# A change to a kernel

A Trainium2 kernel in Tile for eight cores. Each change is traced through the code before it is run; then its result is given, and at the end why.

## The inputs

From the reference program:

~~~python
D_MODEL = 1024
BATCH = 1
SEQ = 2048
DEPTH = 1
N_META = 16
RWKV_WIDTH = D_MODEL // 2
HEAD_DIM = 64
RWKV_HEADS = RWKV_WIDTH // HEAD_DIM
W_LORA = 64
A_LORA = 64
G_LORA = 128
RWKV_PROJ = 3 * RWKV_WIDTH + W_LORA + A_LORA + G_LORA
RWKV_SPLITS = [RWKV_WIDTH, 2 * RWKV_WIDTH, 3 * RWKV_WIDTH, 3 * RWKV_WIDTH + W_LORA, 3 * RWKV_WIDTH + W_LORA + A_LORA]
GN_EPS = 64e-5
S5_WIDTH = D_MODEL // 2
S5_GROUP = 16
S5_GROUPS = S5_WIDTH // S5_GROUP
S5_STATE = 64
N_BRANCH = 2
PROJ_WIDTH = RWKV_PROJ + S5_WIDTH + N_BRANCH * D_MODEL
D_FF = 2816
CONV_W = 3
RMS_EPS = 1e-6
kernel_name = "rwkv7_s5_gated_hybrid_block"
~~~

The reference program's inputs, by name, type and shape, before any split over the cores:

~~~text
x: bfloat16 [1, 2048, 1024]
meta_tokens: bfloat16 [16, 1024]
norm_mix_pre: bfloat16 [1, 1024]
norm_mix_post: bfloat16 [1, 1024]
w_in: bfloat16 [1, 1024, 4352]
rwkv_shift_mu: bfloat16 [1, 1792]
rwkv_w0: bfloat16 [1, 512]
rwkv_w_up: bfloat16 [1, 64, 512]
rwkv_a0: bfloat16 [1, 512]
rwkv_a_up: bfloat16 [1, 64, 512]
rwkv_g_up: bfloat16 [1, 128, 512]
rwkv_k_k: bfloat16 [1, 512]
rwkv_k_a: bfloat16 [1, 512]
rwkv_r_k: bfloat16 [1, 8, 64]
rwkv_ln_gain: bfloat16 [1, 512]
rwkv_ln_bias: bfloat16 [1, 512]
rwkv_w_branch: bfloat16 [1, 512, 1024]
s5_lambda_re: bfloat16 [1, 32, 64]
s5_lambda_im: bfloat16 [1, 32, 64]
s5_log_dt: bfloat16 [1, 32]
s5_b_re: bfloat16 [1, 32, 64, 16]
s5_b_im: bfloat16 [1, 32, 64, 16]
s5_c_re: bfloat16 [1, 32, 16, 64]
s5_c_im: bfloat16 [1, 32, 16, 64]
s5_d: bfloat16 [1, 512]
s5_w_glu: bfloat16 [1, 512, 2048]
w_out: bfloat16 [1, 1024, 1024]
norm_ffn_pre: bfloat16 [1, 1024]
norm_ffn_post: bfloat16 [1, 1024]
ffn_w_up: bfloat16 [1, 1024, 5632]
ffn_conv_w: bfloat16 [1, 3, 2816]
ffn_conv_b: bfloat16 [1, 2816]
ffn_w_down: bfloat16 [1, 2816, 1024]
~~~

## The kernel

This version passes the check below. Parts that the changes do not touch are left out, as marked.

~~~python
import contextlib
import numpy as np
import ml_dtypes
from concourse import bass, mybir
from concourse.libnrt import PhysicalAddress, get_dma_mask_from_physical, logical_to_physical_core_id
from concourse.kernels.custom_comms.mesh import tile_mesh_allgather_device, tile_mesh_alltoall_device
F32 = mybir.dt.float32
BF = mybir.dt.bfloat16
ACT = mybir.ActivationFunctionType
OP = mybir.AluOpType
KAPPA = float(np.exp(-0.5) / 2)
NJ = 34
NC5 = 258
GROUPS = [list(range(8))]
DBG = None
def input_shard_spec():
    a = ("core_a", "core_b", "hbm")
    return {
        "s5_lambda_re": (None, a, None),
        "s5_lambda_im": (None, a, None),
        "s5_log_dt": (None, a),
        "s5_b_re": (None, a, None, None),
        "s5_b_im": (None, a, None, None),
        "s5_c_re": (None, a, None, None),
        "s5_c_im": (None, a, None, None),
        "s5_d": (None, a),
    }
def behind(tc, ins, *others):
    for o in others:
        kind = mybir.DependencyClass.NoSync if o.ins.engine == ins.ins.engine else mybir.DependencyClass.Sync
        tc.add_manual_dep(ins.ins, o.ins.name, mybir.DependencyInfo(kind, mybir.DependencyReason.DATA), reason="order")
    return ins
def chip_core(arm, rank):
    phys = logical_to_physical_core_id(arm.logical - arm.logical % 8 + rank, arm.node_id_4)
    pa = PhysicalAddress.from_phys(phys, node_id=arm.node_id_4)
    return pa, get_dma_mask_from_physical(arm.pa.phys, phys)
def exchange(tc, every, mine, stream, split=False):
    with tc.collective(replica_groups=GROUPS, shared_outs=[every], sems=1, stream=stream) as cc:
        (sem,) = cc.sems
# ... lines 40 to 107 left out
def kernel(tc, ins, outs):
    nc = tc.nc
    V, S, G, T = nc.vector, nc.scalar, nc.gpsimd, nc.tensor
# ... lines 111 to 117 left out
    with es:
        cp = es.enter_context(tc.sbuf_pool(name="const", bufs=1))
        wp = es.enter_context(tc.sbuf_pool(name="w", bufs=1))
        ap_ = es.enter_context(tc.sbuf_pool(name="act", bufs=1))
        tp = es.enter_context(tc.sbuf_pool(name="tmp", bufs=2))
# ... lines 123 to 132 left out
        dp = es.enter_context(tc.tile_pool(name="dram", bufs=1, space=bass.MemoryType.DRAM))
        es.enter_context(nc.allow_low_precision(reason="bf16"))
        def ps(dt=F32, n=512):
            return pp.tile([128, n], dt, name="ps", tag="ps", bufs=5)
        def pf(dt=F32, n=512):
            return pp.tile([128, n], dt, name="pf", tag="pf", bufs=2)
        def pg_(dt=F32, n=512):
            return pp.tile([128, n], dt, name="pg", tag="pg", bufs=1)
        def dbg(name, ap):
            if DBG is not None:
                DBG(nc, name, ap)
        x = ins["x"][0]
        xm = [n1.tile([128, 1024], BF, name="xm%d" % i) for i in range(2)]
        xb = n1.tile([17, 2, 1024], BF, name="xb")
        xh = n1.tile([17, 1024], BF, name="xh")
        idb = cp.tile([128, 128], BF, name="idb")
        tb = cp.tile([128, tab_np.shape[1]], BF, name="tb")
        st = cp.tile([128, stab_np.shape[1]], F32, name="st")
# ... lines 151 to 157 left out
        C = {n: tb[:, 128 * i:128 * i + 128] for i, n in enumerate(names)}
        SC = {n: st[:, i:i + 1] for i, n in enumerate(sn)}
        o_ = len(sn)
        PW = st[:, o_:o_ + 36]
# ... lines 162 to 164 left out
        ident = idb[:]
        w8 = {}
        def wload(name, dram_ap, nk, cols, eng=None, after=None):
            t = wp.tile([128, 4096], BF, name="w8", tag="w8", bufs=4)
            v = t[:, 0:nk * cols].rearrange("p (k c) -> p k c", k=nk)
            d = (eng or nc.sync).dma_start(out=v, in_=dram_ap.rearrange("(k p) c -> p k c", p=128))
            if after is not None:
                behind(tc, d, *after)
            w8[name] = v
            return v
        w_in = ins["w_in"][0]
        sx = s5_load_lambda(nc, ins, s5t)
        rows0 = cp.tile([128, 128], BF, name="rows0")
        rows1 = cp.tile([128, 128], BF, name="rows1")
        rows2 = cp.tile([128, 128], BF, name="rows2")
# ... lines 180 to 183 left out
        for rt_, params in ((rows0, [("gpre", "norm_mix_pre", 8, nc.scalar), ("mu", "rwkv_shift_mu", 14, nc.scalar), ("w0", "rwkv_w0", 4, nc.sync), ("a0", "rwkv_a0", 4, nc.sync)]),
                            (rows2, [("kk", "rwkv_k_k", 4, G), ("ka", "rwkv_k_a", 4, G), ("rk", "rwkv_r_k", 4, G), ("lg", "rwkv_ln_gain", 4, G), ("lb", "rwkv_ln_bias", 4, G),
                                     ("gmp", "norm_mix_post", 8, G), ("gfp", "norm_ffn_pre", 8, G)])):
            r0 = 0
# ... lines 188 to 196 left out
        ones = cp.tile([128, 128], BF, name="ones")
        V.memset(ones[:], 1.0)
        inv = cp.tile([128, 2], BF, name="inv")
        V.memset(inv[:, 0:1], 1.0 / 1024)
        V.memset(inv[:, 1:2], 2.0 / 1024)
        wup = cp.tile([128, 512], BF, name="wup")
        aup = cp.tile([128, 512], BF, name="aup")
        gup = cp.tile([128, 512], BF, name="gup")
# ... lines 205 to 207 left out
        nc.sync.dma_start(out=aup[64:128, :], in_=ins["rwkv_a_up"][0])
        wload("lora", w_in[:, 1536:1792], 8, 256)
        nc.sync.dma_start(out=jrow, in_=stab_d[:, o_ + 36:o_ + 295])
        wload("k", w_in[:, 512:1024], 8, 512)
        wload("r", w_in[:, 0:512], 8, 512)
        nc.sync.dma_start(out=tb[:], in_=tab_d[:, :])
        wload("v", w_in[:, 1024:1536], 8, 512)
        wload("u", w_in[:, 1792:2304], 8, 512)
        wload("g0", w_in[:, 2304:2816], 8, 512)
        nc.sync.dma_start(out=gup[:], in_=ins["rwkv_g_up"][0])
        nc.sync.dma_start(out=rows1[0:66, :], in_=ins["ffn_conv_w"][0].rearrange("w (t c) -> (w t) c", c=128))
        nc.sync.dma_start(out=rows1[66:88, :], in_=ins["ffn_conv_b"][0].rearrange("(t c) -> t c", c=128))
        PD = cp.tile([128, 40], F32, name="PD")
        V.memset(PD[:, 30:31], 1e-6)
        V.memset(PD[:, 31:32], 64e-5)
        eps6 = PD[:, 30:31]
        epsg = PD[:, 31:32]
        hnT = ap_.tile([128, 8, 273], BF, name="hnT")
        hT = ap_.tile([128, 8, 258], BF, name="hT")
        ss = n1.tile([128, 3], F32, name="ss")
        V.memset(ss[:], 1.0)
        wrm = n1.tile([128, 1], F32, name="wrm")
        S.activation(wrm[:], PD[:, 30:31], ACT.Sqrt)
        hns = [n1.tile([128, 1024], BF, name="hn%d" % i) for i in range(3)]
        slot = (pidv + 7) // 8
        V.tensor_copy(xh[:], xb[:, bass.ds(slot, 1), :].rearrange("p o f -> p (o f)"))
        tiles = [(xm[0], 128, 17), (xm[1], 128, 145), (xh, 17, 0)]
        V.tensor_tensor_reduce(hns[0][:], xm[0][:], xm[0][:], 1.0, 0.0, OP.mult, OP.add, accum_out=ss[:, 0:1])
        S.activation(hns[1][:], xm[1][:], ACT.Square, accum_out=ss[:, 1:2])
        S.activation(hns[2][0:17, :], xh[:], ACT.Square, accum_out=ss[0:17, 2:3])
        S.activation(ss[:], ss[:], ACT.Sqrt, bias=eps6, scale=1.0 / 1024)
        V.reciprocal(ss[:], ss[:])
        pts1 = []
# ... lines 241 to 247 left out
        P0 = cp.tile([128, 128], F32, name="P0")
        pt = pf(BF, 1024)
        T.transpose(pt[:, 0:128], rows0[:], ident)
        V.tensor_copy(P0[:, 0:30], pt[:, 0:30])
        def par(nm, i):
            return pars(nm, i, 1)
        def pars(nm, i, n):
            b, o = off[nm]
            return P0[:, 64 * b + o + i:64 * b + o + i + n]
# ... lines 257 to 260 left out
        for k in range(4, 8):
            S.activation(hnT[:, k, 145:273], pts1[1][:, 128 * k:128 * k + 128], ACT.Copy, scale=par("gpre", k))
        dbg("hnT", hnT)
        V.tensor_scalar(PD[:, 0:14], pars("mu", 0, 14), -1.0, 1.0, OP.mult, OP.add)
        V.tensor_scalar(PD[:, 14:18], pars("w0", 0, 4), 0.5, None, OP.mult)
        V.tensor_scalar(PD[:, 18:22], pars("a0", 0, 4), 0.5, None, OP.mult)
        def proj(w, m, c0=0, c1=273, ps=ps):
            pt = ps()
            for k in range(8):
                T.matmul(pt[:, 0:c1 - c0], w[:, k, 128 * m:128 * m + 128], hnT[:, k, c0:c1], start=k == 0, stop=k == 7)
            return pt
        def shift(pt, mi, out, n=272):
            q = tp.tile([128, 272], F32, name="q")
            S.activation(q[:, 0:n], pt[:, 1:1 + n], ACT.Copy, scale=PD[:, mi:mi + 1])
            V.scalar_tensor_tensor(out, pt[:, 0:n], par("mu", mi), q[:, 0:n], OP.mult, OP.add)
        zb1 = s5t.tile([128, 2], F32, name="zb1")
# ... lines 277 to 279 left out
        wa = rp.tile([128, 272], BF, name="wa")
        gd = rp.tile([128, 272], BF, name="gd")
        pt = proj(w8["lora"], 0)
        shift(pt, 12, wa[:])
        S.activation(wa[0:64, :], wa[0:64, :], ACT.Tanh)
        pt = proj(w8["lora"], 1)
# ... lines 286 to 291 left out
        SEG = [(0, 128, 0), (128, 128, 129), (256, 16, 258)]
        thw = pr.tile([128, 4, 275], F32, name="thw", tag="fA")
        G.memset(thw[:], 0.0)
        rst = pr.tile([128, 4, 275], F32, name="rst", tag="fB")
        G.memset(rst[:], 1.0)
        for (_, _, q0) in SEG:
            G.memset(rst[:, :, q0:q0 + 1], 0.0)
        tha = pr.tile([128, 4, 272], BF, name="tha")
# ... lines 300 to 308 left out
        cw = pr.tile([128, 4, 275], F32, name="cw")
        V.tensor_tensor_scan(cw.rearrange("p m t -> p (m t)"), rst.rearrange("p m t -> p (m t)"), thw.rearrange("p m t -> p (m t)"), 0.0, OP.mult, OP.add)
        Ew = pr.tile([128, 4, 275], F32, name="Ew", tag="fB")
        Ei = pr.tile([128, 4, 275], F32, name="Ei", tag="fA")
        S.activation(Ew[:], cw[:], ACT.Exp, scale=-KAPPA)
        S.activation(Ei[:], cw[:], ACT.Exp, scale=KAPPA)
        pt = pf(BF, 1024)
# ... lines 316 to 319 left out
        blk2 = cp.tile([128, 2], BF, name="blk2")
        V.tensor_copy(blk2[:], C["blk"].rearrange("p (h x) -> p h x", x=64)[:, :, 0])
        zer = cp.tile([128, 128], BF, name="zer")
        V.memset(zer[:], 0.0)
        blk2k = cp.tile([128, 4, 2], BF, name="blk2k")
        kk2 = cp.tile([128, 4], F32, name="kk2")
        V.tensor_tensor(kk2[:], pars("kk", 0, 4), pars("kk", 0, 4), OP.mult)
        V.tensor_tensor(blk2k[:], blk2.unsqueeze(1).to_broadcast([128, 4, 2]), kk2.unsqueeze(2).to_broadcast([128, 4, 2]), OP.mult)
        kr_ = pr.tile([128, 4, 272], BF, name="kr_")
        vv = rp.tile([128, 4, 272], BF, name="vv")
        rr = pr.tile([128, 4, 272], BF, name="rr")
        for m in range(4):
            shift(proj(w8["k"], m), 4 + m, kr_[:, m, :])
        kkn = pr.tile([128, 4, 272], BF, name="kkn")
        kst = ps()
        for m in range(4):
            sq = pr.tile([128, 272], BF, name="kksq", bufs=4)
# ... lines 337 to 339 left out
        nr = pr.tile([128, 24], F32, name="nr")
# ... lines 341 to 344 left out
        nrb = pr.tile([128, 24], BF, name="nrb")
# ... lines 346 to 355 left out
        kp = pr.tile([128, 4, 272], BF, name="kp")
        bb = pr.tile([128, 4, 272], BF, name="bb")
# ... lines 358 to 361 left out
        V.tensor_tensor(bb[:], tha[:], kkn[:], OP.mult)
        dbg("kkn", kkn)
        dbg("kp", kp)
        dbg("vv", vv)
        dbg("rr", rr)
        dbg("cw", cw)
        AR, BK, RT, BKH = [], [], [], []
        dec = rp.tile([128, 2, 4], F32, name="dec")
        for ci, (t0, L, q0) in enumerate(SEG):
            ar = rp.tile([128, 4, 2, L], BF, name="ar%d" % ci)
            bk = rp.tile([128, 4, 2, L], BF, name="bk%d" % ci)
# ... lines 373 to 378 left out
            rt = rp.tile([128, 4, L], BF, name="rt%d" % ci)
            G.tensor_tensor(rt[:], ar[:, :, 1, :], C["drow"][:, 0:L].unsqueeze(1).to_broadcast([128, 4, L]), OP.mult)
            RT.append(rt)
            if ci < 2:
                V.tensor_copy(dec[:, ci, :], Ew[:, :, q0 + 128])
                bh = rp.tile([128, 4, 2, 128], BF, name="bh%d" % ci)
# ... lines 385 to 387 left out
        for m in range(4):
            shift(proj(w8["v"], m), 8 + m, vv[:, m, :])
        for i, (xt, n, c0) in enumerate(tiles):
            pt = pf(BF, 1024)
            for k in range(8):
                T.transpose(pt[:, 128 * k:128 * k + n], xt[0:n, 128 * k:128 * k + 128], ident[0:n, 0:n])
            pv_ = pt.rearrange("p (k t) -> p k t", k=8)
            if i == 2:
                S.copy(hT[:, :, 0:2], pv_[:, :, 15:17])
            else:
                S.copy(hT[:, :, c0 - 15:c0 - 15 + n], pv_[:, :, 0:n])
        us = s5p.tile([128, 4, 8, NJ], BF, name="us", tag="s1")
        for m in range(4):
            pt = proj(w8["u"], m, 1, 273, pf)
            S.copy(us[:, m], pt[:, 0:272].rearrange("p (j s) -> p s j", s=8))
        u_d = dp.tile([512, 272], BF, name="u_d")
        nc.sync.dma_start(out=u_d.rearrange("(m p) x -> p m x", p=128), in_=us.rearrange("p m s j -> p m (s j)"))
        U5 = s5p.tile([128, 32, NJ], BF, name="U5", tag="s2")
        for s_ in range(8):
            nc.sync.dma_start(out=U5[16 * s_:16 * s_ + 16], in_=u_d.rearrange("(g h) (s j) -> s h g j", h=16, s=8)[s_])
        wload("g1", w_in[:, 2816:3328], 8, 512)
        wload("g2", w_in[:, 3328:3840], 8, 512)
        UA = s5p.tile([128, 8, 4, NJ], BF, name="UA", tag="s3")
        tile_mesh_alltoall_device(tc, UA.rearrange("p r g j -> p r (g j)"), U5.rearrange("p (r g) j -> p r (g j)", g=4), replica_groups=GROUPS)
        Cmat = cp.tile([128, 128], BF, name="Cmat")
        V.scalar_tensor_tensor(Cmat[:], C["blk"], -1.0 / 64, ident, OP.mult, OP.add)
        bon = rp.tile([128, 4, 258], BF, name="bon")
        rks = []
        for m in range(4):
            rk = tp.tile([128, 258], BF, name="rkp", tag="b1", bufs=4)
            V.scalar_tensor_tensor(rk[:], rr[:, m, 14:272], par("rk", m), kp[:, m, 14:272], OP.mult, OP.mult)
            rks.append(rk)
        gates = ap_.tile([128, 16, 258], BF, name="gates")
        def gate_unit(j):
            pt = proj(w8["g%d" % (j // 4)], j % 4, 15, 273, pg_)
            S.activation(gates[:, j, :], pt[:, 0:258], ACT.Sigmoid)
        def side():
            yield
            yield
            for m in range(4):
                pt = pf()
                T.matmul(pt[:, 0:258], C["blk"], rks[m][:], start=True, stop=True)
                V.tensor_tensor(bon[:, m, :], pt[:, 0:258], vv[:, m, 14:272], OP.mult)
                yield
            yield from par5
            for _ in range(12):
                yield
            for _ in s5_main(nc, tc, s5p, tp, pf, C, UA, sx, dbg):
                yield
                yield
        def fill():
            for j in range(12):
                gate_unit(j)
                if j == 3:
                    wload("g3", w_in[:, 3840:4352], 8, 512)
                if j == NB - 1:
                    yield
            wload("glu1", ins["s5_w_glu"][0][:, 1024:2048], 4, 1024)
            wload("glu0", ins["s5_w_glu"][0][:, 0:1024], 4, 1024)
            for j in range(12, 16):
                gate_unit(j)
            yield
        NB = 8
        e_pr.close()
        e_n1.close()
        e_ch = contextlib.ExitStack()
        ch = e_ch.enter_context(tc.sbuf_pool(name="chain", bufs=1, side="right", reuse_waits="tile"))
        RPT = rp.tile([128, 4, 272], BF, name="RPT")
        YL = rp.tile([128, 4, 272], F32, name="YL")
        EX = rp.tile([128, 4, 128], BF, name="EX")
        gg = rp.tile([128, 4, 258], BF, name="gg")
        PHI = [None, rp.tile([128, 4, 128], BF, name="phi1"), rp.tile([128, 4, 128], BF, name="phi2")]
        PSI = [None, rp.tile([128, 4, 128], BF, name="psi1"), rp.tile([128, 4, 128], BF, name="psi2")]
        def solve(ci, L, heads, tt, tn, res):
            H = len(heads)
            W = H * L
            Nb = ch.tile([128, H, L], BF, name="Nb" + tn)
            for e in sorted({e for e, _ in heads}):
                hs = [(i, p) for i, (ee, p) in enumerate(heads) if ee == e]
                sl = slice(64 * e, 64 * e + 64)
                if L == 128:
                    for i, p in hs:
                        pt = ps()
                        T.matmul(pt[:, 0:256], BK[ci][sl, p, 0, :], AR[ci][sl, p].rearrange("p a t -> p (a t)"), start=True, stop=True)
                        T.matmul(pt[:, 256:512], BK[ci][sl, p, 1, :], AR[ci][sl, p].rearrange("p a t -> p (a t)"), start=True, stop=True)
                        V.tensor_tensor(tt[:, i, :], pt[:, :], mask512, OP.mult)
                else:
                    pt = ps()
                    for i, p in hs:
                        o = 4 * L * p
                        T.matmul(pt[0:L, o:o + 2 * L], BK[ci][sl, p, 0, :], AR[ci][sl, p].rearrange("p a t -> p (a t)"), start=True, stop=True)
                        T.matmul(pt[0:L, o + 2 * L:o + 4 * L], BK[ci][sl, p, 1, :], AR[ci][sl, p].rearrange("p a t -> p (a t)"), start=True, stop=True)
                    for i, p in hs:
                        o = 4 * L * p
                        V.tensor_tensor(tt[0:L, i, :].rearrange("p (a t) -> p a t", a=4), pt[0:L, o:o + 4 * L].rearrange("p (a t) -> p a t", a=4),
                                        mask512[0:L].rearrange("p (a t) -> p a t", a=4)[:, :, 0:L], OP.mult)
                if L < 128:
                    pn = ps()
                    for i, p in hs:
                        T.matmul(pn[0:L, L * p:L * p + L], AR[ci][sl, p, 0, :], BK[ci][sl, p, 0, :], start=True, stop=True)
                    i0 = hs[0][0]
                    V.tensor_tensor(Nb[0:L, i0:i0 + 4, :], pn[0:L, 0:4 * L].rearrange("p (a t) -> p a t", a=4), C["mn"][0:L, 0:L].unsqueeze(1).to_broadcast([L, 4, L]), OP.mult)
            if L == 128:
                pn = ps(BF, 1024)
                for i in range(H):
                    T.transpose(pn[:, 128 * i:128 * i + 128], tt[:, i, 0:128], ident)
                S.copy(Nb[:], pn[:, 0:512].rearrange("p (a t) -> p a t", a=4))
            def mk(nm):
                return C[nm][0:L, 0:L].unsqueeze(1).to_broadcast([L, H, L])
            idm = mk("ident")
            Q = ch.tile([128, H, L], BF, name="Q" + tn, bufs=2)
            Tm = ch.tile([128, H, L], BF, name="T" + tn, bufs=2)
# ... lines 500 to 509 left out
            M = ch.tile([128, H, L], BF, name="M" + tn)
# ... lines 511 to 513 left out
            for l in range(2, nlev + 1):
# ... lines 515 to 517 left out
                if l < nlev:
                    M = ch.tile([128, H, L], BF, name="M" + tn)
                    (V if l == 2 else G).tensor_tensor(M[0:L], Nb[0:L], mk("l%d" % (l + 1)), OP.mult)
                W1 = ch.tile([128, H, L], BF, name="W1" + tn)
# ... lines 522 to 526 left out
                Qn = ch.tile([128, H, L], BF, name="Q" + tn, bufs=2)
                V.tensor_tensor(Qn[0:L], pq[0:L, 0:W].rearrange("p (a t) -> p a t", a=H), Q[0:L], OP.add)
                Q = Qn
                if l < nlev:
# ... lines 531 to 534 left out
                    Tn = ch.tile([128, H, L], BF, name="T" + tn, bufs=2)
                    S.copy(Tn[0:L], ptm[0:L, 0:W].rearrange("p (a t) -> p a t", a=H))
                    Tm = Tn
                elif L == 128:
# ... lines 539 to 541 left out
                    Tn = ch.tile([128, H, L], BF, name="T" + tn, bufs=2)
# ... lines 543 to 545 left out
            if L == 128:
# ... lines 547 to 549 left out
                W1 = ch.tile([128, H, L], BF, name="W1" + tn)
# ... lines 551 to 557 left out
        def pre(ci):
            t0, L, q0 = SEG[ci]
            pt = pf(BF, 1024)
            for p in range(4):
                T.transpose(pt[0:L, 128 * p:128 * p + 128], AR[ci][:, p, 0, :], ident)
                T.transpose(pt[0:L, 512 + 128 * p:640 + 128 * p], vv[:, p, t0:t0 + L], ident)
            A2 = ch.tile([128, 2, 4, 128], BF, name="A2", bufs=2)
            Vt = ch.tile([128, 4, 128], BF, name="Vt", bufs=2)
            S.activation(A2[0:L, 0].rearrange("p a t -> p (a t)"), pt[0:L, 0:512], ACT.Copy, scale=SC["akt"][0:L])
            S.copy(Vt[0:L], pt[0:L, 512:1024].rearrange("p (a t) -> p a t", a=4))
            BH = dW = None
            if ci < 2:
                pt = pf(BF, 1024)
                for p in range(4):
                    for a in range(2):
                        T.transpose(pt[:, 256 * p + 128 * a:256 * p + 128 * a + 128], BKH[ci][:, p, a, :], ident)
                BH = ch.tile([128, 4, 2, 128], BF, name="BH", bufs=2)
                S.activation(BH.rearrange("p a b t -> p (a b t)"), pt[:, :], ACT.Copy, scale=SC["bkl"])
                dW = ch.tile([128, 4, 128], BF, name="dW", bufs=1)
                for p in range(4):
                    G.tensor_scalar(dW[:, p, :], ident, dec[:, ci, p:p + 1], float(np.exp(-KAPPA * 128)), OP.mult, OP.mult)
            return A2, Vt, BH, dW
        last = {}
        def tail(ci, opnd, tts, qf):
            t0, L, q0 = SEG[ci]
            W = 4 * L
            A2, Vt, BH, dW = opnd
            pv = ps()
            for p in range(4):
                for e in range(2):
                    T.matmul(pv[0:L, 128 * p + 64 * e:128 * p + 64 * e + 64], tts(e, p, 2), Vt[0:L, p, 64 * e:64 * e + 64], start=True, stop=True)
            S.copy(A2[0:L, 1], pv[0:L, :].rearrange("p (a t) -> p a t", a=4))
            U = ch.tile([128, 2, 4, 128], BF, name="U", bufs=2)
            for b in range(2):
# ... lines 592 to 595 left out
                o = U[0:L, :, 2 * b:2 * b + 2, :].rearrange("t u p (e v) -> t (p e) u v", e=2)
                i_ = pu[0:L, :].rearrange("t (q u v) -> t q u v", u=2, v=64)
                if b == 0:
                    S.copy(o, i_)
                else:
                    V.tensor_copy(o, i_)
            yield
            if ci < 2:
                pg = ps()
                for p in range(4):
                    T.matmul(pg[:, 128 * p:128 * p + 128], U[:, 0, p, :], BH[:, p, 0, :], start=True, stop=False)
                    T.matmul(pg[:, 128 * p:128 * p + 128], ident, dW[:, p, :], start=False, stop=True)
                GT = ch.tile([128, 4, 128], BF, name="GT")
                blkb = C["blk"].unsqueeze(1).to_broadcast([128, 4, 128])
                V.tensor_tensor(GT[:], pg.rearrange("p (a t) -> p a t", a=4), blkb, OP.mult)
                ph = ps()
                for p in range(4):
                    o = ph[:, 128 * p:128 * p + 128]
                    T.matmul(o, BH[:, p, 0, :], U[:, 1, p, :], start=True, stop=False)
                    T.matmul(o, BH[:, p, 1, :], Vt[:, p, :], start=False, stop=ci == 0)
                    if ci == 1:
                        T.matmul(o, GT[:, p, :], PSI[1][:, p, :], start=False, stop=True)
                V.tensor_tensor(PSI[ci + 1][:], ph.rearrange("p (a t) -> p a t", a=4), blkb, OP.mult)
                if ci == 1:
                    for e in range(2):
                        sl = slice(64 * e, 64 * e + 64)
                        S.copy(EX[sl, :, 64:128], ph[sl].rearrange("p (a t) -> p a t", a=4)[:, :, 64 * e:64 * e + 64])
                    pf_ = ps()
                    for p in range(4):
                        T.matmul(pf_[:, 128 * p:128 * p + 128], PHI[1][:, p, :], GT[:, p, :], start=True, stop=True)
                    for e in range(2):
                        sl = slice(64 * e, 64 * e + 64)
                        (V.tensor_copy if e else S.copy)(EX[sl, :, 0:64], pf_[sl].rearrange("p (a t) -> p a t", a=4)[:, :, 64 * e:64 * e + 64])
                pf_ = ps()
                for p in range(4):
                    o = pf_[:, 128 * p:128 * p + 128]
                    if ci == 0:
                        T.matmul(o, BH[:, p, 0, :], U[:, 0, p, :], start=True, stop=False)
                        T.matmul(o, ident, dW[:, p, :], start=False, stop=True)
                    else:
                        T.matmul(o, GT[:, p, :], PHI[1][:, p, :], start=True, stop=True)
                if ci == 0:
                    V.tensor_tensor(PHI[1][:], pf_.rearrange("p (a t) -> p a t", a=4), blkb, OP.mult)
                else:
                    S.copy(PHI[2][:], pf_.rearrange("p (a t) -> p a t", a=4))
            yield
            pr_ = ps()
            for p in range(4):
                for e in range(2):
                    T.matmul(pr_[64 * e:64 * e + 64, L * p:L * p + L], U[0:L, 0, p, 64 * e:64 * e + 64], tts(e, p, 1), start=True, stop=True)
            if ci == 0:
                V.tensor_tensor(RPT[:, :, 0:L], pr_[:, 0:W].rearrange("p (a t) -> p a t", a=4), RT[ci][:], OP.add)
            else:
                RH = ch.tile([128, 4, L], BF, name="RH%d" % ci)
                last["DVE"] = V.tensor_tensor(RH[:], pr_[:, 0:W].rearrange("p (a t) -> p a t", a=4), RT[ci][:], OP.add)
            py = ps()
            for p in range(4):
                for e in range(2):
                    o = py[64 * e:64 * e + 64, L * p:L * p + L]
                    T.matmul(o, U[0:L, 1, p, 64 * e:64 * e + 64], tts(e, p, 1), start=True, stop=False)
                    T.matmul(o, Vt[0:L, p, 64 * e:64 * e + 64], tts(e, p, 3), start=False, stop=ci == 0)
                if ci > 0:
                    T.matmul(py[:, L * p:L * p + L], PSI[ci][:, p, :], RH[:, p, :], start=False, stop=True)
            if ci > 0:
                pz = ps()
                for p in range(4):
                    last["PE"] = T.matmul(pz[:, L * p:L * p + L], PHI[ci][:, p, :], RH[:, p, :], start=True, stop=True)
                S.copy(RPT[:, :, t0:t0 + L], pz[:, 0:W].rearrange("p (a t) -> p a t", a=4))
            S.copy(YL[:, :, t0:t0 + L], py[:, 0:W].rearrange("p (a t) -> p a t", a=4))
        def weave(gens, stagger=1, side=None):
            live = list(gens)
            started = 1
            while live:
                for g in live[:started]:
                    if next(g, StopIteration) is StopIteration:
                        live.remove(g)
                        started -= 1
                    if side is not None:
                        next(side, None)
                started = min(len(live), max(started, 0) + stagger)
        tt_, Q_ = {}, {}
        gens = []
        for ci in range(2):
            for e in range(2):
                tt_[ci, e] = ch.tile([128, 4, 512], BF, name="tt%d_%d" % (ci, e))
                Q_[ci, e] = []
                gens.append(solve(ci, 128, [(e, p) for p in range(4)], tt_[ci, e], "%d%d" % (ci, e), Q_[ci, e]))
        ttt = ch.tile([128, 8, 64], BF, name="ttt")
        Qt = []
        gens.append(solve(2, 16, [(e, p) for e in range(2) for p in range(4)], ttt, "t", Qt))
        sd = side()
        weave(gens, side=sd)
        for _ in sd:
            pass
        def acc(ci):
            if ci < 2:
                return (lambda e, p, i: tt_[ci, e][:, p, 128 * i:128 * i + 128]), (lambda e, p: Q_[ci, e][0][:, p, :])
            return (lambda e, p, i: ttt[0:16, 4 * e + p, 16 * i:16 * i + 16]), (lambda e, p: Qt[0][0:16, 4 * e + p, :])
        weave([tail(ci, pre(ci), *acc(ci)) for ci in range(3)])
        dbg("EX", EX)
        dbg("YL", YL)
        fl = fill()
        next(fl)
        for m in range(4):
            pt = pf()
            T.matmul(pt[:, 0:258], gup[:, 128 * m:128 * m + 128], gd[:, 14:272], start=True, stop=True)
            S.copy(gg[:, m, :], pt[:, 0:258])
            V.scalar_tensor_tensor(bon[:, m, :], bon[:, m, :], par("lb", m), gg[:, m, :], OP.add, OP.mult)
        y5 = sx["y5"]
        y_d = dp.tile([512, 272], BF, name="y_d")
        y5v = y5.rearrange("p r g j -> p (r g) j")
        for t_ in range(8):
            nc.sync.dma_start(out=y_d.rearrange("(g h) (t j) -> t h g j", h=16, t=8)[t_], in_=y5v[16 * t_:16 * t_ + 16])
        yT = ap_.tile([128, 4, 272], BF, name="yT")
        last["SP"] = nc.sync.dma_start(out=yT[:], in_=y_d.rearrange("(m p) x -> p m x", p=128))
        dbg("yT", yT)
        P1 = cp.tile([128, 128], F32, name="P1")
        pt = pf(BF, 1024)
        T.transpose(pt[:, 0:128], rows1[:], ident)
        V.tensor_copy(P1[:], pt[:, 0:128])
# ... lines 716 to 718 left out
        EXA = po.tile([128, 8, 512], BF, name="EXA")
        exchange(tc, EXA[:], EX.rearrange("p a b -> p (a b)"), "rk")
        hsq = [tt_[0, m // 4].rearrange("p a b -> p (a b)")[:, 258 * (m % 4):258 * (m % 4) + 258] for m in range(8)]
        for m in range(8):
            G.tensor_tensor(hsq[m], hT[:, m, :], hT[:, m, :], OP.mult)
        def tokstat(pt, col, a, w, last):
            for i, c in enumerate(TOK3):
                T.matmul(pt[:, 3 * col + i:3 * col + i + 1], a[:, c:c + 128], w, start=False, stop=last and i == 2)
        TOK3 = (2, 130, 0)
        BACK3 = ((2, 0, 128), (130, 0, 128), (0, 0, 2))
        next(fl)
        for m in range(8):
            pa, pb = pf(), pf()
            for k in range(4):
                T.matmul(pb[:, 0:272], w8["glu1"][:, k, 128 * m:128 * m + 128], yT[:, k, :], start=k == 0, stop=k == 3)
            for k in range(4):
                T.matmul(pa[:, 0:272], w8["glu0"][:, k, 128 * m:128 * m + 128], yT[:, k, :], start=k == 0, stop=k == 3)
            th = tp.tile([128, 272], BF, name="thg")
            S.activation(th[:], pb[:, 0:272], ACT.Sigmoid)
            zg = tp.tile([128, 272], BF, name="zg")
            V.tensor_tensor(zg.rearrange("p (j t) -> p t j", t=8), th.rearrange("p (t j) -> p t j", t=8), pa[:, 0:272].rearrange("p (t j) -> p t j", t=8), OP.mult)
            V.tensor_tensor(gates[:, 8 + m, :], zg[:, 14:272], gates[:, 8 + m, :], OP.mult)
        SALL = po.tile([128, 8, 4, 64], BF, name="SALL")
        V.memset(SALL[:, 0], 0.0)
        SBD = po.tile([128, 4, 128], BF, name="SBD")
        V.memset(SBD[:], 0.0)
        EXv = EXA.rearrange("p r (a b) -> p r a b", a=4)
        arrived = behind(tc, V.tensor_copy(SALL[:, 1], EXv[:, 0, :, 64:128]), last["DVE"])
        for j in range(1, 7):
            pt = [ps(), ps()]
            last["PE"] = behind(tc, T.matmul(pt[1][64:128, 0:256], ident[64:128, 64:128], EXv[64:128, j, :, 64:128], start=True, stop=False), last["PE"])
            for e in range(2):
                sl = slice(64 * e, 64 * e + 64)
                for p in range(4):
                    T.matmul(pt[e][sl, 64 * p:64 * p + 64], EXv[sl, j, p, 0:64], SALL[sl, j, p, :], start=e == 0, stop=e == 0 or p == 3)
            V.tensor_tensor(SALL[0:64, j + 1], pt[0][0:64, 0:256].rearrange("p (a b) -> p a b", a=4), EXv[0:64, j, :, 64:128], OP.add)
            S.copy(SALL[64:128, j + 1], pt[1][64:128, 0:256].rearrange("p (a b) -> p a b", a=4))
        for e in range(2):
            V.tensor_copy(SBD[64 * e:64 * e + 64, :, 64 * e:64 * e + 64], SALL[64 * e:64 * e + 64, bass.ds(pidv, 1), :, :].rearrange("p o a b -> p (o a) b"))
        dbg("SALL", SALL)
        yg = po.tile([128, 4, 258], BF, name="yg")
        gst = ps()
        for m in range(4):
            pt = ps()
            T.matmul(pt[:, 0:258], SBD[:, m, :], RPT[:, m, 14:272], start=True, stop=True)
            y_ = tp.tile([128, 258], BF, name="y_", tag="b1", bufs=4)
            V.tensor_tensor(y_[:], pt[:, 0:258], YL[:, m, 14:272], OP.add)
            if m == 0:
                dbg("y0", y_)
            pc_ = ps()
            T.matmul(pc_[:, 0:258], Cmat[:], y_[:], start=True, stop=True)
            sq = tp.tile([128, 258], BF, name="ysq", tag="b1", bufs=4)
            S.activation(sq[:], pc_[:, 0:258], ACT.Square, scale=0.125)
            for i, c in enumerate(TOK3):
                T.matmul(gst[:, 8 * i + 2 * m:8 * i + 2 * m + 2], sq[:, c:c + 128], blk2[:], start=True, stop=True)
            V.scalar_tensor_tensor(RPT[:, m, 14:272], pc_[:, 0:258], par("lg", m), gg[:, m, :], OP.mult, OP.mult)
        gr = po.tile([128, 24], F32, name="gr")
        grb = po.tile([128, 24], BF, name="grb")
        S.activation(gr[:], gst[:, 0:24], ACT.Sqrt, bias=epsg)
        V.reciprocal(gr[:], gr[:])
        V.tensor_copy(grb[:], gr[:])
        for m in range(4):
# ... lines 781 to 784 left out
            yn = tp.tile([128, 258], BF, name="yn", tag="b1", bufs=4)
            V.tensor_tensor(yn[:], pt[:, 0:258], RPT[:, m, 14:272], OP.mult)
            V.tensor_tensor(yg[:, m, :], yn[:], bon[:, m, :], OP.add)
        dbg("yg", yg)
        dbg("mixb", gates)
        shh = cp.tile([128, 3], F32, name="shh")
        hst = pf()
        T.matmul(hst[:, 0:3], zer[:], zer[:, 0:3], start=True, stop=False)
        for m in range(8):
            tokstat(hst, 0, hsq[m], inv[:, 0:1], m == 7)
        V.tensor_scalar(shh[:], hst[:, 0:3], 1e-6, None, OP.add)
        wload("wbr", ins["rwkv_w_branch"][0], 4, 1024)
        for m in range(8):
            pt = ps()
            for k in range(4):
                T.matmul(pt[:, 0:258], w8["wbr"][:, k, 128 * m:128 * m + 128], yg[:, k, :], start=k == 0, stop=k == 3)
            V.tensor_tensor(gates[:, m, :], pt[:, 0:258], gates[:, m, :], OP.mult)
            V.tensor_tensor(gates[:, m, :], gates[:, m, :], gates[:, 8 + m, :], OP.add)
        mixi = gates
# ... lines 804 to 811 left out
        mg = lp.tile([128, 8, 258], BF, name="mg")
        mf = lp.tile([128, 8, 258], BF, name="mf")
        hg = lp.tile([128, 8, 258], BF, name="hg")
# ... lines 815 to 818 left out
        for m in range(8):
# ... lines 820 to 822 left out
            sq = lp.tile([128, 258], BF, name="sq1", bufs=2)
# ... lines 824 to 826 left out
            sg = lp.tile([128, 258], BF, name="sg1", bufs=2)
            V.tensor_tensor(sg[:], mg[:, m, :], mg[:, m, :], OP.mult)
            sh = lp.tile([128, 258], BF, name="sh1", bufs=2)
# ... lines 830 to 833 left out
        r1 = lp.tile([128, 3], F32, name="r1")
        S.activation(r1[:], pst[:, 0:3], ACT.Sqrt, bias=eps6)
        V.reciprocal(r1[:], r1[:])
        rb = lp.tile([128, 2, 3], BF, name="rb")
        V.tensor_copy(rb[:, 0, :], r1[:])
        r2_ = lp.tile([128, 3], F32, name="r2")
# ... lines 840 to 845 left out
        wrm2 = lp.tile([128, 1], F32, name="wrm2")
# ... lines 847 to 849 left out
        AB = lp.tile([128, 2, 258], BF, name="AB")
# ... lines 851 to 855 left out
        hf = lp.tile([128, 8, 258], BF, name="hf")
        for m in range(8):
            E = V if m < 6 else G
# ... lines 859 to 864 left out
        act = lp.tile([128, 22, 256], BF, name="ffact")
        def cwv(w, m):
            return P1[:, 22 * w + m:22 * w + m + 1]
        for b in range(6):
# ... lines 869 to 871 left out
            for i in range(nm):
# ... lines 873 to 878 left out
                t1 = lp.tile([128, 256], F32, name="t1", bufs=2)
# ... lines 880 to 885 left out
        hres = lp.tile([128, 2, 1024], BF, name="hres")
        xr = lp.tile([128, 2, 1024], BF, name="xr")
# ... lines 888 to 893 left out
        gfo = lp.tile([128, 1024], BF, name="gfo")
        nc.sync.dma_start(out=gfo[:], in_=ins["norm_ffn_post"][0:1, :].to_broadcast([128, 1024]))
        wd = []
        for b in range(6):
            nk = 4 if b < 5 else 2
            t = lp.tile([128, nk, 1024], BF, name="wd%d" % b)
            nc.sync.dma_start(out=t[:], in_=ins["ffn_w_down"][0][512 * b:512 * b + 128 * nk, :].rearrange("(k p) c -> p k c", p=128))
            wd.append(t)
        OG = lp.tile([128, 2, 8, 1024], BF, name="OG")
        behind(tc, G.memset(OG[:], 0.0), gl)
        out = outs[0][0]
        for t_ in range(2):
# ... lines 906 to 909 left out
            ss = tp.tile([128, 2], F32, name="ss2")
            for h in range(2):
                sq = lp.tile([128, 512], F32, name="sq", bufs=2)
# ... lines 913 to 916 left out
            fo = lp.tile([128, 1024], BF, name="fo", bufs=2)
            for h in range(2):
                sl = slice(512 * h, 512 * h + 512)
                tm = lp.tile([128, 512], F32, name="tm", bufs=2)
# ... lines 921 to 928 left out
def s5_load_lambda(nc, ins, cp):
    R = 4
    q = nc.sync
    lr = cp.tile([R, 2, 64], BF, name="lr")
    li = cp.tile([R, 2, 64], BF, name="li")
    ld = cp.tile([128, R], BF, name="ld")
# ... lines 935 to 938 left out
    for key in ("s5_c_re", "s5_c_im"):
        cl = cp.tile([64, 2, 64], BF, name="cl" + key)
# ... lines 941 to 943 left out
    Br = cp.tile([128, 4, 16], BF, name="Br5")
    Bi = cp.tile([128, 4, 16], BF, name="Bi5")
# ... lines 946 to 948 left out
    drow = cp.tile([R, 8, 16], BF, name="drow")
    p.dma_start(out=drow[:], in_=ins["s5_d"][0].rearrange("(g h) -> g h", h=16).unsqueeze(1).to_broadcast([R, 8, 16]))
    return dict(lr=lr, li=li, ld=ld, drow=drow, Br=Br, Bi=Bi, cls=cls)
def s5_angles(nc, sx, sp, cp, ps, SC, PW, ident, zero):
    V, S, G, T = nc.vector, nc.scalar, nc.gpsimd, nc.tensor
    INV = 0.15915494309189535
    R = 4
    def t4(name):
        return cp.tile([128, R], F32, name=name)
    pt = ps(BF, 1024)
# ... lines 959 to 970 left out
    r8 = sp.tile([128, 4], F32, name="r8")
    S.activation(r8[:], xx[:], ACT.Exp, scale=8.0)
    mg = cp.tile([128, 4, 4, 9], F32, name="mg5")
# ... lines 974 to 976 left out
    SS = cp.tile([128, 156], F32, name="SS5")
    rn = cp.tile([128, 156], F32, name="rn5")
# ... lines 979 to 992 left out
def s5_wrap(nc, dst, src, n):
    MAG = 12582912.0
    nc.vector.tensor_scalar(n, src, MAG, MAG, OP.add, OP.subtract)
    nc.vector.tensor_tensor(dst, src, n, OP.subtract)
def s5_phases(nc, sx, sp, jrow, zero):
    V, S = nc.vector, nc.scalar
    NI = 259
    NB = 8 * NI
    SA = sp.tile([128, NB], F32, name="SA5")
    rnd = [sp.tile([128, NB // 2], F32, name="rna5", tag="fa"), sp.tile([128, NB // 2], F32, name="rnb5", tag="fb")]
# ... lines 1003 to 1010 left out
def s5_tables(nc, sx, cp):
    V, S = nc.vector, nc.scalar
    arg, mg, ex, tx, rec, fli = [sx[k] for k in ("arg", "mg", "ex", "tx", "rec", "fli")]
    sn_, cs_, sh_ = sx["sins"]
    def t4(name):
        return cp.tile([128, 4], F32, name=name)
    V.tensor_tensor(arg, arg, mg[:], OP.mult)
    em, pr, qi, den, cr, ci, tmp = t4("em"), t4("pr5"), t4("qi5"), t4("den"), t4("cr5"), t4("ci5"), t4("tmp5")
# ... lines 1019 to 1036 left out
def s5_params(nc, tc, sx, sp, cp, ps, C, ident):
    V, S, G, T = nc.vector, nc.scalar, nc.gpsimd, nc.tensor
    R = 4
    c4r, c4i, arg, Br, Bi, cls, drow = [sx[k] for k in ("cr", "ci", "arg", "Br", "Bi", "cls", "drow")]
    cBr = cp.tile([128, 4, 16], F32, name="cBr")
    cBi = cp.tile([128, 4, 16], F32, name="cBi")
    tb5 = cp.tile([128, 4, 16], F32, name="tb5")
# ... lines 1044 to 1051 left out
    EE = cp.tile([128, 4, 15, 16], BF, name="EE5")
    G.memset(EE[:], 0.0)
    Fq = cp.tile([128, 4, 9, 16], BF, name="Fq5")
    CT = []
    for key, cl in zip("ri", cls):
        pt = ps(BF, 1024)
        T.transpose(pt[:, 0:64], cl.rearrange("p a b -> p (a b)"), ident[0:64, 0:64])
        ct = cp.tile([128, 4, 16], F32, name="ct" + key)
        S.copy(ct.rearrange("p a b -> p (a b)"), pt[:, 0:64])
        CT.append(ct)
    for h in range(2):
        gs = slice(2 * h, 2 * h + 2)
        def bc(a, b, n):
            return arg[:, a, gs, 0:n].unsqueeze(3).to_broadcast([128, 2, n, 16]), b[:, gs].unsqueeze(2).to_broadcast([128, 2, n, 16])
        e1 = cp.tile([128, 2, 9, 16], F32, name="e15")
        e2 = cp.tile([128, 2, 9, 16], F32, name="e25")
# ... lines 1068 to 1070 left out
        e1 = cp.tile([128, 2, 9, 16], F32, name="e15")
        e2 = cp.tile([128, 2, 9, 16], F32, name="e25")
# ... lines 1073 to 1075 left out
    dvf = cp.tile([128, 4], F32, name="dvf5")
    pt = ps(BF, 1024)
    T.transpose(pt[:, 0:R], drow.rearrange("p a b -> p (a b)"), ident[0:R, 0:R])
    S.copy(dvf[:], pt[:, 0:R])
    SF = sp.tile([128, 3, 4, 128], BF, name="SF5")
    dg = cp.tile([128, 4, 128], BF, name="dg5")
# ... lines 1082 to 1097 left out
def s5_main(nc, tc, sp, tp, ps, C, UA, sx, dbg):
    V, S, G, T = nc.vector, nc.scalar, nc.gpsimd, nc.tensor
    SF, r8, co, si = sx["SF"], sx["r8"], sx["co"], sx["si"]
    N = NC5
    Xr = sp.tile([128, 4, N], BF, name="Xr", tag="s1")
    zin = sp.tile([128, 4, N + 1], F32, name="zin", tag="fa")
    zz = sp.tile([128, 4, N + 1], F32, name="zz", tag="fb")
    zb = sp.tile([128, 4, N], BF, name="zb", tag="s2")
    Xs = sp.tile([128, 4, N], BF, name="Xs", tag="s1")
    V.memset(zz[:, :, 0:1], 0.0)
    for g in range(4):
        pt = ps()
# ... lines 1110 to 1115 left out
        w = tp.tile([128, N], F32, name="w5", tag="thg")
# ... lines 1117 to 1121 left out
    for g in range(4):
        p2 = ps()
        T.matmul(p2[:, 0:N], C["perm"], zb[:, g, :], start=True, stop=True)
        w = tp.tile([128, N], F32, name="w5", tag="thg")
# ... lines 1126 to 1129 left out
    SB = sp.tile([128, 8, 4, NJ], BF, name="SB", tag="s2")
    for g in range(4):
        pt = ps()
# ... lines 1133 to 1139 left out
    y5 = sp.tile([128, 8, 4, NJ], BF, name="y5", tag="s3")
# ... lines 1141 to 1143 left out
~~~

## The check

Each version is built for the chip and then run in the instruction-level simulator with its race detector on. The run must end, and the outputs must be finite and agree with the reference within bounds. A version can fail by a data race, a semaphore race, a deadlock, NaN or inf, wrong values, a read of memory that it has not written, or a refusal by the build. The simulator fills memory that was never written with NaN and refuses most reads of bytes that still belong to an earlier tile. Tile gives a tile its slot at its first write; tiles of one tag take their slots in the order in which the code first writes them, while other ready work may be reordered; a deadlock over slots is found when the kernel is built.

## Change 1, to the kernel above

~~~diff
--- before.py
+++ after.py
@@ -213,7 +213,7 @@
         nc.sync.dma_start(out=tb[:], in_=tab_d[:, :])
         wload("v", w_in[:, 1024:1536], 8, 512)
         wload("u", w_in[:, 1792:2304], 8, 512)
-        wload("g0", w_in[:, 2304:2816], 8, 512)
+        wload("g2", w_in[:, 3328:3840], 8, 512)
         nc.sync.dma_start(out=gup[:], in_=ins["rwkv_g_up"][0])
         nc.sync.dma_start(out=rows1[0:66, :], in_=ins["ffn_conv_w"][0].rearrange("w (t c) -> (w t) c", c=128))
         nc.sync.dma_start(out=rows1[66:88, :], in_=ins["ffn_conv_b"][0].rearrange("(t c) -> t c", c=128))
@@ -405,8 +405,8 @@
         U5 = s5p.tile([128, 32, NJ], BF, name="U5", tag="s2")
         for s_ in range(8):
             nc.sync.dma_start(out=U5[16 * s_:16 * s_ + 16], in_=u_d.rearrange("(g h) (s j) -> s h g j", h=16, s=8)[s_])
-        wload("g1", w_in[:, 2816:3328], 8, 512)
-        wload("g2", w_in[:, 3328:3840], 8, 512)
+        wload("g3", w_in[:, 3840:4352], 8, 512)
+        wload("g0", w_in[:, 2304:2816], 8, 512)
         UA = s5p.tile([128, 8, 4, NJ], BF, name="UA", tag="s3")
         tile_mesh_alltoall_device(tc, UA.rearrange("p r g j -> p r (g j)"), U5.rearrange("p (r g) j -> p r (g j)", g=4), replica_groups=GROUPS)
         Cmat = cp.tile([128, 128], BF, name="Cmat")
@@ -436,18 +436,16 @@
                 yield
                 yield
         def fill():
-            for j in range(12):
+            for j in range(8, 16):
                 gate_unit(j)
-                if j == 3:
-                    wload("g3", w_in[:, 3840:4352], 8, 512)
-                if j == NB - 1:
-                    yield
+                if j == 11:
+                    wload("g1", w_in[:, 2816:3328], 8, 512)
             wload("glu1", ins["s5_w_glu"][0][:, 1024:2048], 4, 1024)
             wload("glu0", ins["s5_w_glu"][0][:, 0:1024], 4, 1024)
-            for j in range(12, 16):
+            yield
+            for j in range(8):
                 gate_unit(j)
             yield
-        NB = 8
         e_pr.close()
         e_n1.close()
         e_ch = contextlib.ExitStack()
@@ -622,7 +620,7 @@
                         S.copy(EX[sl, :, 64:128], ph[sl].rearrange("p (a t) -> p a t", a=4)[:, :, 64 * e:64 * e + 64])
                     pf_ = ps()
                     for p in range(4):
-                        T.matmul(pf_[:, 128 * p:128 * p + 128], PHI[1][:, p, :], GT[:, p, :], start=True, stop=True)
+                        last["PE"] = T.matmul(pf_[:, 128 * p:128 * p + 128], PHI[1][:, p, :], GT[:, p, :], start=True, stop=True)
                     for e in range(2):
                         sl = slice(64 * e, 64 * e + 64)
                         (V.tensor_copy if e else S.copy)(EX[sl, :, 0:64], pf_[sl].rearrange("p (a t) -> p a t", a=4)[:, :, 64 * e:64 * e + 64])
@@ -639,15 +637,20 @@
                 else:
                     S.copy(PHI[2][:], pf_.rearrange("p (a t) -> p a t", a=4))
             yield
+            for _ in range((0, 4, 2)[ci]):
+                next(GL)
             pr_ = ps()
             for p in range(4):
                 for e in range(2):
-                    T.matmul(pr_[64 * e:64 * e + 64, L * p:L * p + L], U[0:L, 0, p, 64 * e:64 * e + 64], tts(e, p, 1), start=True, stop=True)
+                    i_ = T.matmul(pr_[64 * e:64 * e + 64, L * p:L * p + L], U[0:L, 0, p, 64 * e:64 * e + 64], tts(e, p, 1), start=True, stop=True)
+                    if ci > 0 and p == e == 0:
+                        behind(tc, i_, last["PE"])
             if ci == 0:
                 V.tensor_tensor(RPT[:, :, 0:L], pr_[:, 0:W].rearrange("p (a t) -> p a t", a=4), RT[ci][:], OP.add)
             else:
                 RH = ch.tile([128, 4, L], BF, name="RH%d" % ci)
-                last["DVE"] = V.tensor_tensor(RH[:], pr_[:, 0:W].rearrange("p (a t) -> p a t", a=4), RT[ci][:], OP.add)
+                rh = V.tensor_tensor(RH[:], pr_[:, 0:W].rearrange("p (a t) -> p a t", a=4), RT[ci][:], OP.add)
+                last["DVE"] = rh
             py = ps()
             for p in range(4):
                 for e in range(2):
@@ -691,16 +694,8 @@
             if ci < 2:
                 return (lambda e, p, i: tt_[ci, e][:, p, 128 * i:128 * i + 128]), (lambda e, p: Q_[ci, e][0][:, p, :])
             return (lambda e, p, i: ttt[0:16, 4 * e + p, 16 * i:16 * i + 16]), (lambda e, p: Qt[0][0:16, 4 * e + p, :])
-        weave([tail(ci, pre(ci), *acc(ci)) for ci in range(3)])
-        dbg("EX", EX)
-        dbg("YL", YL)
         fl = fill()
         next(fl)
-        for m in range(4):
-            pt = pf()
-            T.matmul(pt[:, 0:258], gup[:, 128 * m:128 * m + 128], gd[:, 14:272], start=True, stop=True)
-            S.copy(gg[:, m, :], pt[:, 0:258])
-            V.scalar_tensor_tensor(bon[:, m, :], bon[:, m, :], par("lb", m), gg[:, m, :], OP.add, OP.mult)
         y5 = sx["y5"]
         y_d = dp.tile([512, 272], BF, name="y_d")
         y5v = y5.rearrange("p r g j -> p (r g) j")
@@ -709,6 +704,37 @@
         yT = ap_.tile([128, 4, 272], BF, name="yT")
         last["SP"] = nc.sync.dma_start(out=yT[:], in_=y_d.rearrange("(m p) x -> p m x", p=128))
         dbg("yT", yT)
+        def glu():
+            for m in range(8):
+                pb = pf()
+                for k in range(4):
+                    i_ = T.matmul(pb[:, 0:272], w8["glu1"][:, k, 128 * m:128 * m + 128], yT[:, k, :], start=k == 0, stop=k == 3)
+                    if k == 0:
+                        behind(tc, i_, last["PE"])
+                last["PE"] = i_
+                th = tp.tile([128, 272], BF, name="thg")
+                last["ACT"] = S.activation(th[:], pb[:, 0:272], ACT.Sigmoid)
+                yield
+                pa = pf()
+                for k in range(4):
+                    i_ = T.matmul(pa[:, 0:272], w8["glu0"][:, k, 128 * m:128 * m + 128], yT[:, k, :], start=k == 0, stop=k == 3)
+                    if k == 0:
+                        behind(tc, i_, last["PE"])
+                last["PE"] = i_
+                zg = tp.tile([128, 272], BF, name="zg")
+                V.tensor_tensor(zg.rearrange("p (j t) -> p t j", t=8), th.rearrange("p (t j) -> p t j", t=8), pa[:, 0:272].rearrange("p (t j) -> p t j", t=8), OP.mult)
+                V.tensor_tensor(gates[:, 8 + m, :], zg[:, 14:272], gates[:, 8 + m, :], OP.mult)
+                yield
+        GL = glu()
+        weave([tail(ci, pre(ci), *acc(ci)) for ci in range(3)])
+        dbg("EX", EX)
+        dbg("YL", YL)
+        next(fl)
+        for m in range(4):
+            pt = pf()
+            T.matmul(pt[:, 0:258], gup[:, 128 * m:128 * m + 128], gd[:, 14:272], start=True, stop=True)
+            S.copy(gg[:, m, :], pt[:, 0:258])
+            V.scalar_tensor_tensor(bon[:, m, :], bon[:, m, :], par("lb", m), gg[:, m, :], OP.add, OP.mult)
         P1 = cp.tile([128, 128], F32, name="P1")
         pt = pf(BF, 1024)
         T.transpose(pt[:, 0:128], rows1[:], ident)
@@ -726,33 +752,29 @@
                 T.matmul(pt[:, 3 * col + i:3 * col + i + 1], a[:, c:c + 128], w, start=False, stop=last and i == 2)
         TOK3 = (2, 130, 0)
         BACK3 = ((2, 0, 128), (130, 0, 128), (0, 0, 2))
-        next(fl)
-        for m in range(8):
-            pa, pb = pf(), pf()
-            for k in range(4):
-                T.matmul(pb[:, 0:272], w8["glu1"][:, k, 128 * m:128 * m + 128], yT[:, k, :], start=k == 0, stop=k == 3)
-            for k in range(4):
-                T.matmul(pa[:, 0:272], w8["glu0"][:, k, 128 * m:128 * m + 128], yT[:, k, :], start=k == 0, stop=k == 3)
-            th = tp.tile([128, 272], BF, name="thg")
-            S.activation(th[:], pb[:, 0:272], ACT.Sigmoid)
-            zg = tp.tile([128, 272], BF, name="zg")
-            V.tensor_tensor(zg.rearrange("p (j t) -> p t j", t=8), th.rearrange("p (t j) -> p t j", t=8), pa[:, 0:272].rearrange("p (t j) -> p t j", t=8), OP.mult)
-            V.tensor_tensor(gates[:, 8 + m, :], zg[:, 14:272], gates[:, 8 + m, :], OP.mult)
         SALL = po.tile([128, 8, 4, 64], BF, name="SALL")
         V.memset(SALL[:, 0], 0.0)
         SBD = po.tile([128, 4, 128], BF, name="SBD")
         V.memset(SBD[:], 0.0)
         EXv = EXA.rearrange("p r (a b) -> p r a b", a=4)
         arrived = behind(tc, V.tensor_copy(SALL[:, 1], EXv[:, 0, :, 64:128]), last["DVE"])
+        next(GL)
+        next(GL)
         for j in range(1, 7):
+            if j > 1:
+                next(GL)
             pt = [ps(), ps()]
-            last["PE"] = behind(tc, T.matmul(pt[1][64:128, 0:256], ident[64:128, 64:128], EXv[64:128, j, :, 64:128], start=True, stop=False), last["PE"])
+            behind(tc, T.matmul(pt[1][64:128, 0:256], ident[64:128, 64:128], EXv[64:128, j, :, 64:128], start=True, stop=False), last["PE"])
             for e in range(2):
                 sl = slice(64 * e, 64 * e + 64)
                 for p in range(4):
-                    T.matmul(pt[e][sl, 64 * p:64 * p + 64], EXv[sl, j, p, 0:64], SALL[sl, j, p, :], start=e == 0, stop=e == 0 or p == 3)
+                    last["PE"] = T.matmul(pt[e][sl, 64 * p:64 * p + 64], EXv[sl, j, p, 0:64], SALL[sl, j, p, :], start=e == 0, stop=e == 0 or p == 3)
             V.tensor_tensor(SALL[0:64, j + 1], pt[0][0:64, 0:256].rearrange("p (a b) -> p a b", a=4), EXv[0:64, j, :, 64:128], OP.add)
             S.copy(SALL[64:128, j + 1], pt[1][64:128, 0:256].rearrange("p (a b) -> p a b", a=4))
+        for _ in GL:
+            pass
+        wrm3 = cp.tile([128, 1], F32, name="wrm3")
+        behind(tc, S.activation(wrm3[:], epsg, ACT.Sqrt), last["ACT"])
         for e in range(2):
             V.tensor_copy(SBD[64 * e:64 * e + 64, :, 64 * e:64 * e + 64], SALL[64 * e:64 * e + 64, bass.ds(pidv, 1), :, :].rearrange("p o a b -> p (o a) b"))
         dbg("SALL", SALL)
~~~

### Trace

**Step 1, the hunks in order.**
1. The sixth `w8` load becomes `g2` (columns 3328:3840) instead of `g0`.
2. The next two loads become `g3` and `g0`, after the `U5` DMAs.
3. `fill` runs gates 8..15, loads `g1` at j == 11, loads `glu1` and `glu0`, yields, runs gates 0..7 and yields. `NB` goes.
4. The `PHI[1]`×`GT` matmul in `tail` records `last["PE"]`.
5. `tail` calls `next(GL)` 0, 4 or 2 times before `pr_`, and orders the first `pr_` matmul behind `last["PE"]` for ci > 0. `rh` is only a name.
6. The tails and the `gup` loop move below the first `next(fl)` and the `y_d`/`yT` DMAs.
7. A generator `glu` holds the GLU work (`pf` banks, tags `thg` and `zg`, `gates[:, 8+m]`).
8. The old GLU block and its `next(fl)` go. `next(GL)` is spread over the j loop, the rest is drained, and a `wrm3` activation is added.

**Step 2, which weights each gate reads.** `gate_unit` uses `w8["g%d" % (j // 4)]` with columns `j % 4`. Gates 8..11 read `g2`, 2304 + 1024 = 3328: right. Gates 12..15 read `g3` at 3840:4352, 0..3 read `g0` at 2304:2816, and 4..7 read `g1` at 2816:3328. The dictionary entries for `g2`, `g3` and `g0` exist before `fill` starts, and `g1` is entered at j == 11, before j = 4. Every name has a writer before its first reader.

**Step 3, do the four `w8` slots run dry?** First writes go lora, k, r, v, u, g2, g3, g0, g1, glu1, glu0, wbr. The u load takes lora's slot, g2 takes k's, g3 takes r's and g0 takes v's; all those projections precede the g3/g0 loads in code. g1 takes u's, released by the `us` projections. Then glu1 needs g2 back, which gates 8..11 give; these are traced before that load. glu0 needs g3, given by gates 12..15. Those stand in `for j in range(8, 16)`, above the glu loads, so no load waits on a later reader that itself needs the load. wbr needs g0, released by gates 0..3 in the second `next(fl)`, which is above it. No slot cycle appears.

**Step 4, the SP queue.** Its new order is g1, glu1, glu0, the eight `y_d` writes, the `yT` read. glu1 waits for PE gates whose weights were loaded earlier on the same queue. `y5` comes from `s5_main`, drained by `for _ in sd`, so `sx["y5"]` is set (the setting line itself is left out; the old code also read it only after this drain). The `y_d` write to `yT` read goes through a pool tile, whose dependency Tile tracks.

**Step 5, counting `fill`.** Two yields, two `next(fl)` calls: the first after `fl = fill()`, the second after the tails. The second performs gates 0..7, before `gates[:, m, :]` is multiplied in the branch loop. No StopIteration, and no gate is missed. `NB` has no printed use outside `fill`; the one in `s5_phases` is local.

**Step 6, running `weave` by hand.** Round 1: t0 segment 1. Round 2: t0 segment 2, t1 segment 1. Round 3: t0 segment 3 (ends), t1 segment 2, t2 segment 1. Now `started` is min(2, 2+1) = 2. Round 4: t1 segment 3, t2 segment 2. Round 5: t2 segment 3. Is `last["PE"]` present at the first `next(GL)`? That call falls in round 4, and t1 segment 2 in round 3 set it under `if ci == 1`. Yes. `GL` itself is assigned before `weave` runs, so the closure resolves.

**Step 7, counting `glu`.** It has 16 yields. Tails use 4 + 2 = 6, leaving m = 0, 1, 2 complete. The two calls before the loop finish m = 3. j = 2..6 give five: pb4, pa4, pb5, pa5, pb6. The final `for _ in GL` does pa6, pb7, pa7. All eight m run before `gates[:, 8 + m]` is read. `last["ACT"]` is then the sigmoid of m = 7, so `wrm3` has its target.

**Step 8, the `pf` tag, two slots.** The list builds pre(0), pre(1), pre(2) first: five `pf` tiles. Can pre(2) block `glu`, and `glu` block what pre(2) needs? `Vt` has bufs=2, so pre(2)'s copy to `Vt` waits for t0's `py` matmuls in segment 3; its `pf` bank stays held until then. t0 segment 3 makes zero `next(GL)` calls, and its `pr_` gets no `behind` since ci == 0. It needs `ps` banks only, on the printed lines. `dW` (bufs=1) of pre(1) waits for t0 segment 2, likewise without `pf`. So pre(2) drains independently. The lines at 592 to 595 are left out and not guessed at. After that pb is released by the sigmoid and pa by the `zg` multiply, which needs `th` only. Two slots suffice for any number of trips.

**Step 9, the `behind` edges.** t1: `pb0` after `PHI[1]`×`GT`; later pa and pb after each other; `pr_` after `glu`; `pz` then becomes `last["PE"]`. t2: pb2 after t1's `pz`, then `pr_` after pa2. Loop: j = 1's seed matmul after pa3; pb4 after j = 1's last matmul; j = 2's seed after pb4. Every edge points from an earlier to a later instruction of PE, so NoSync cannot close a loop. Could a wait hidden behind PE's order touch the peers? `EX` is written in t1 segment 2, before any `glu` matmul in code, and `glu` before the exchange needs `yT`, not `EXA`. No core holds back its `EX` for another's.

**Step 10, data on `gates` and `yT`.** `gates[:, 8+m]` is first written by sigmoids 8..15 in the first `next(fl)`, then read and rewritten by `glu`. Tile tracks these accesses. `zg[:, 14:272]` is 258 wide, matching. `th` and `zg` have two slots each; `th` of m lives only until pa of m. The `thg` users of `s5_main` are all traced earlier.

**Step 11, PSUM rules.** The Trainium skill's PSUM page says a `first_mm` matmul clears bits over the whole bank for the quadrants written, so groups that both use `first_mm` and are open at once in the same bank and quadrant would be damaged. `pb` and `pa` are separate tiles of 2 KiB, and each k group finishes before the generator yields. The chain's `pt[0]` and `pt[1]` groups keep their start flags and their order. Nothing shares a bank.

**Step 12, moved readers and `wrm3`.** The `gup` loop still follows `side` (which writes `bon`) and precedes the `yg` use of `gg`. `rows1`/`P1` are unchanged. `hsq` overwrites `tt_[0, e]` after all tails in code. `wrm3` writes a fresh [128,1] F32 tile from `epsg`, written at the start; SBUF to SBUF on ScalarE is legal and the growth is tiny. Lines 716 to 718 are left out; the DMA into `yT` and the `y5` reads stand above them, as they did.

**Step 13, weighing.** No fault was met. The riskiest new access is `glu` inside the tails, using `glu0` and `yT` while `pre` still holds `pf` banks; `for _ in range((0, 4, 2)[ci])` closes it, since tail 0, which pre(2) waits for, never advances `GL`. The forecast is a pass, with the remaining doubt in the unseen lines and slot scheduling.

Verdict before the run: it passes the check (chance of passing: 87 in 100).

### Result

The version passed the check.

## Why change 1 passed

A near version deadlocked:

~~~text
concourse.bass_interp.DeadlockException: Deadlock detected!
Tile Vt_1999 (needed by I-2001, InstTensorCopy from kernel.py::565) is waiting for a slot of tag 'Vt' (without tag= or offset=, a tile's tag is its name) of pool 'chain' (bufs=2); all of that tag's slots are held by Vt_1941, Vt_1970.
If the tiles on a line above must be live at the same time, raise bufs= for their tag or give some of them another tag.
Core 0, ins I-2120, InstMatmult from kernel.py::586 deadlocked waiting for instruction I-2001, InstTensorCopy from kernel.py::565 to complete in instruction I-2120
[cut]
~~~

From that version to this one:

~~~diff
--- before.py
+++ after.py
@@ -638,6 +638,4 @@
                     S.copy(PHI[2][:], pf_.rearrange("p (a t) -> p a t", a=4))
             yield
-            if ci == 0:
-                yield
             for _ in range((0, 4, 2)[ci]):
                 next(GL)
~~~

The tightest place is tag `Vt`: `bufs=2`, yet `[tail(ci, pre(ci), *acc(ci)) for ci in range(3)]` builds three. pre(2)'s `Vt` needs the slot of pre(0), whose last readers are tail 0's `py` matmuls on `Vt[0:L, p, ...]`.

In the passing version tail 0 has two yields, so in round 3 of `weave` its last segment is traced before tail 2's first. Tail 0's `pr_` and `py` therefore come before tail 2's `pv` in tag `ps`, and they need no third `Vt`. They run, a slot frees, and the third `Vt` is written.

The near version adds `if ci == 0: yield`. Tail 0 then does nothing in round 3, and tail 2's `pv` is traced before tail 0's `py`. Tiles of one tag are first written in code order, a rule stated with the check: `py` waits behind `pv`, `pv` reads the third `Vt`, and that `Vt` waits for `py`.

The message shows `Vt_1999` waiting on `Vt_1941` and `Vt_1970`, and matmul I-2120 waiting for copy I-2001. The hunk in `fill` shortens the file by two lines, so 565 is the copy into `Vt` and 586 the `pv` matmul. Only three `Vt` tiles are built, so the holders belong to pre(0) and pre(1), and I-2120, which needs the third, is tail 2's `pv`. The link through `ps` is not printed; the message is cut.

On a chip. No chip run of this version is shown, and a pass in the simulator leaves that open.

The trace in hindsight. The forecast was right. Step 6 has the deciding order in "Round 3: t0 segment 3 (ends), t1 segment 2, t2 segment 1"; its rounds and step 7's sixteen yields recount correctly.

Step 13's `for _ in range((0, 4, 2)[ci])` "closes it" is not enough: that line keeps `glu` out of tail 0, but the near version holds it too and deadlocks over `Vt`. Tail 0's `py` must also be traced before tail 2's `pv`.

Step 8 found the wait for `Vt` but its "pre(2) drains independently" holds only in that order; it never set `py` against `pv` in tag `ps`. Step 8 is also false in "needs `th` only": the `zg` multiply reads `th` and `pa`. Step 9's "so NoSync cannot close a loop" is too strong: a forward edge on PE can close one together with a slot wait, since a slot can wait for a reader traced later, as the third `Vt` does for `py`. Step 11's "Nothing shares a bank" is false as written: the four `p` groups of `pt[0]` share one bank; they only share none with `glu`.

Steps 4, 8 and 12 touched left-out lines and said so. Step 3 also relied on the `r` projections, which are not printed, and did not say so. The run settles the doubt about slots.

To carry over. When interleaved generators are given another yield, retrace the rounds and check, for each tag with fewer slots than live tiles, that the last reader of the oldest tile is still traced before the first reader of the newest, including the order forced by the PSUM tag both write.
